# Two transformer layers: differential and latent attention, each with a gated FFN

A Trainium2 kernel in Tile, and a series of changes to it. Each change is traced through the code, then its result is given.

The kernel runs 256 tokens, as two tiles of 128, through differential attention, an FFN, latent attention and a second FFN, with norms and residual adds between them. Weights arrive by DMA in `wst`, or in `wr` for `unit`, are split into high and low parts in `whi` and `wlo`, and `mm3` forms each product with them on TensorE from three matmuls into a PSUM bank. `tr` keeps two PSUM banks throughout; the other six are `mm` in an attention stage, and four `mm` plus two `wp` in an FFN stage. In the FFN, `unit` multiplies a pair of hidden blocks by the output weights with seven products instead of eight, keeping running sums in `pa` and `pc` that `gather` carries with a sign into `y`; its steps are interleaved with the loads of the next block by `next(steps, None)`. Tile derives all waits and slot releases from the accesses to each tile.

## The inputs

The reference program's inputs, by name, type and shape:

~~~text
x: float32 [1, 256, 2048]
positions: int32 [1, 256]
norm_gains: float32 [2, 4, 2048]
diff_w_qkv: float32 [1, 2048, 6144]
diff_lambda: float32 [1, 4, 128]
diff_subln: float32 [1, 256]
diff_w_o: float32 [1, 2048, 2048]
mla_w_down: float32 [1, 2048, 1088]
mla_q_norm: float32 [1, 512]
mla_kv_norm: float32 [1, 512]
mla_w_uq: float32 [1, 512, 3072]
mla_w_ukv: float32 [1, 512, 4096]
mla_w_o: float32 [1, 2048, 2048]
ffn_w_in: float32 [2, 2048, 11264]
ffn_w_out: float32 [2, 5632, 2048]
~~~

## The kernel

This version passes the check below.

~~~python
import math
from contextlib import ExitStack
import concourse.bass as bass
import concourse.tile as tile
from concourse import mybir
from concourse.masks import make_identity
from concourse._compat import with_exitstack
F32 = mybir.dt.float32
F32R = mybir.dt.float32r
BF16 = mybir.dt.bfloat16
I32 = mybir.dt.int32
AF = mybir.ActivationFunctionType
ALU = mybir.AluOpType
AX = mybir.AxisListType
P = 128
SEQ = 256
NT = SEQ // P
D = 2048
KC = D // P
CW = 512
NCG = D // CW
FFN = 5632
NBLK = FFN // CW
EPS = 1e-6
DIFF_HEADS = 8
MLA_HEADS = 16
LAMBDA_INIT = 0.8 - 0.6 * math.exp(-0.3 * 0)
MASKED = -1e30
MAGIC = 12582912.0
TWO_PI_A = 6.28125
TWO_PI_B = 0.0019350051879882812
TWO_PI_C = 2.0 * math.pi - TWO_PI_A - TWO_PI_B
PI_BELOW = 3.1415925
@with_exitstack
def trunk_kernel(ctx: ExitStack, tc: tile.TileContext, a: dict):
    nc = tc.nc
    PSUM = bass.MemoryType.PSUM
    const = ctx.enter_context(tc.tile_pool(name="const", bufs=1))
    xpool = ctx.enter_context(tc.tile_pool(name="xpool", bufs=1))
    mid = ctx.enter_context(tc.tile_pool(name="mid", bufs=5))
    ypool = ctx.enter_context(tc.tile_pool(name="ypool", bufs=1))
    wst = ctx.enter_context(tc.tile_pool(name="wst", bufs=2))
    whi = ctx.enter_context(tc.tile_pool(name="whi", bufs=6))
    wlo = ctx.enter_context(tc.tile_pool(name="wlo", bufs=6))
    gp = ctx.enter_context(tc.tile_pool(name="gp", bufs=3))
    small = ctx.enter_context(tc.tile_pool(name="small", bufs=4))
    sb = ctx.enter_context(tc.tile_pool(name="sb", bufs=2))
    tr = ctx.enter_context(tc.tile_pool(name="tr", bufs=2, space=PSUM))
    mm = sba = wr = wp = None
    def attention_pools(stack):
        nonlocal mm, sba
        sba = stack.enter_context(tc.tile_pool(name="sba", bufs=2))
        mm = stack.enter_context(tc.tile_pool(name="mm", bufs=6, space=PSUM))
    def ffn_pools(stack):
        nonlocal mm, wr, wp
        wr = stack.enter_context(tc.tile_pool(name="wr", bufs=3))
        mm = stack.enter_context(tc.tile_pool(name="mm", bufs=4, space=PSUM))
        wp = stack.enter_context(tc.tile_pool(name="wp", bufs=2, space=PSUM))
    def load_split(src, shape, loads=1, parts=1):
        w = wst.tile([P] + shape, F32, tag="w", name="w")
        n = shape[0] // loads
        for i in range(loads):
            nc.sync.dma_start(w[:, i * n : (i + 1) * n], src[:, i * n : (i + 1) * n])
        return split_weight(w, shape, parts)
    def split_weight(w, shape, parts=1):
        both = []
        half = shape[0] // 2
        for h in range(2):
            hi = whi.tile([P, half] + shape[1:], F32R, tag="whi", name="whi")
            lo = wlo.tile([P, half] + shape[1:], F32R, tag="wlo", name="wlo")
            n = half // parts
            for i in range(parts):
                c = slice(i * n, (i + 1) * n)
                split_to(hi[:, c], lo[:, c], w[:, h * half + i * n : h * half + (i + 1) * n])
            both += [(hi[:, i], lo[:, i]) for i in range(half)]
        return both
    def mm3(out, lhs, rhs, first, last, more=False):
        lh, ll = lhs
        rh, rl = rhs
        nc.tensor.matmul(out, lh, rh, start=first, stop=False, skip_group_check=more)
        nc.tensor.matmul(out, lh, rl, start=False, stop=False, skip_group_check=more)
        nc.tensor.matmul(out, ll, rh, start=False, stop=last, skip_group_check=more)
    def split_to(hi, lo, src):
        nc.scalar.copy(hi, src)
        nc.vector.tensor_tensor(lo, src, hi.bitcast(F32), op=ALU.subtract)
    def transpose_split(hi, lo, src, gain):
        pt = tr.tile([P, CW], F32, tag="tr", name="pt")
        for j in range(4):
            nc.tensor.transpose(pt[:, j * P : (j + 1) * P], src[:, j * P : (j + 1) * P], ident)
        ptv = pt.rearrange("p (k t) -> p k t", k=4)
        if gain is None:
            split_to(hi, lo, ptv)
            return
        xg = sb.tile([P, 4, P], F32, tag="xn", name="xg")
        nc.vector.tensor_tensor(xg, ptv, gain.unsqueeze(2).broadcast_to([P, 4, P]), op=ALU.mult)
        split_to(hi, lo, xg)
    def rsqrt_mean(ss, n, name):
        ms = small.tile([P, 1], F32, tag="ms", name="ms")
        nc.gpsimd.tensor_scalar(ms, ss, 1.0 / n, EPS, op0=ALU.mult, op1=ALU.add)
        r = small.tile([P, 1], F32, tag=name, name=name)
        nc.gpsimd.tensor_tensor(r, ms, mhalf, op=ALU.pow)
        return r
    def gain_piece(row, cg):
        g = gp.tile([P, CW], F32, tag="g", name="g")
        nc.sync.dma_start(g, row[cg * CW : (cg + 1) * CW].partition_broadcast(P))
        return g
    def sumsq(src, out):
        junk = sb.tile([P, CW], BF16, tag="junk", name="junk", bufs=1)
        shape = list(src.shape)
        nc.scalar.activation(junk[:, : shape[1]], src, AF.Square, accum_out=out)
    clock = [0.0]
    pending = []
    def later(after, step):
        pending.append((clock[0] + after, len(pending), step))
    def tick(us):
        clock[0] += us
        while True:
            due = sorted(e for e in pending if e[0] <= clock[0] + 1e-6)
            if not due:
                return
            pending[pending.index(due[0])] = (math.inf, 0, None)
            due[0][2]()
    gT = const.tile([P, 72], F32, name="gT")
    ident = const.tile([P, P], F32, name="ident")
    make_identity(nc, ident)
    mhalf = const.tile([P, 1], F32, name="mhalf")
    nc.gpsimd.memset(mhalf, -0.5)
    x = xpool.tile([P, NT, D], F32, tag="x", name="x")
    xTh = xpool.tile([P, KC, SEQ], F32R, tag="xTh", name="xTh")
    xTl = xpool.tile([P, KC, SEQ], F32R, tag="xTl", name="xTl")
    def first_chunk(cg):
        for t in range(NT):
            xs = x[:, t, cg * CW : (cg + 1) * CW]
            nc.sync.dma_start(xs, a["x"][t * P : (t + 1) * P, cg * CW : (cg + 1) * CW])
            if cg == t == 0:
                nc.sync.dma_start(gT, a["gT"])
            ks = slice(cg * 4, cg * 4 + 4)
            ts_ = slice(t * P, (t + 1) * P)
            transpose_split(xTh[:, ks, ts_], xTl[:, ks, ts_], xs, gT[:, cg * 4 : cg * 4 + 4])
    def first_rstd():
        ss0 = small.tile([P, NT, NCG], F32, tag="ss", name="ss0")
        ones = sba.tile([P, P], F32, tag="krT", bufs=1, name="ones")
        nc.vector.memset(ones, 1.0)
        pt = tr.tile([P, CW], F32, tag="tr", name="ptr")
        rows = []
        for t in range(NT):
            for cg in range(NCG):
                sumsq(x[:, t, cg * CW : (cg + 1) * CW], ss0[:, t, cg : cg + 1])
            sst = small.tile([P, 1], F32, tag="sst", name="sst")
            nc.vector.reduce_sum(sst, ss0[:, t, :], axis=AX.X)
            r = rsqrt_mean(sst, D, "r0")
            rr = sba.tile([P, P], F32, tag="o", name="rr")
            nc.vector.tensor_scalar(rr, ones, r, None, op0=ALU.mult)
            nc.tensor.transpose(pt[:, t * P : (t + 1) * P], rr, ident)
            rows.append(r)
        cols = sb.tile([P, 2, SEQ], F32, tag="t2k", bufs=4, name="rcols")
        nc.vector.tensor_scalar(cols[:, 0, :], pt[:, :SEQ], float(P) ** -0.5, None, op0=ALU.mult)
        nc.vector.tensor_copy(cols[:, 1, :], pt[:, :SEQ])
        return rows, cols
    causal, ndist = [], []
    posq = const.tile([P, NT], F32, name="posq")
    subln = const.tile([P, 2 * P], F32, name="subln")
    coef = const.tile([P, 2], F32, name="coef")
    def attention_tables():
        posk_i = sb.tile([P, SEQ], I32, tag="xn", name="posk_i")
        nc.sync.dma_start(posk_i, a["positions"][0].partition_broadcast(P))
        posq_i = const.tile([P, NT], I32, name="posq_i")
        for t in range(NT):
            nc.sync.dma_start(
                posq_i[:, t : t + 1], a["positions"][0, t * P : (t + 1) * P].rearrange("(p o) -> p o", o=1)
            )
        posk = sb.tile([P, SEQ], F32, tag="xn", name="posk")
        nc.vector.tensor_copy(posk, posk_i)
        nc.vector.tensor_copy(posq, posq_i)
        for t in range(NT):
            c = const.tile([P, P * (t + 1)], F32, name=f"causal{t}")
            nc.gpsimd.memset(c, 0.0)
            nc.gpsimd.affine_select(
                out=c, in_=c, compare_op=ALU.is_ge, fill=MASKED, base=t * P,
                pattern=[[-1, P * (t + 1)]], channel_multiplier=1,
            )
            causal.append(c)
        for t in range(NT):
            nk = P * (t + 1)
            d = const.tile([P, nk], F32, name=f"ndist{t}")
            nc.vector.tensor_scalar(d, posk[:, :nk], posq[:, t : t + 1], None, op0=ALU.subtract)
            nc.vector.scalar_tensor_tensor(d, d, -1.0, d, op0=ALU.mult, op1=ALU.min)
            nc.vector.tensor_tensor(d, d, causal[t], op=ALU.add)
            ndist.append(d)
        nc.sync.dma_start(subln, a["diff_subln"][0].partition_broadcast(P))
        nc.vector.tensor_scalar(subln, subln, 1.0 - LAMBDA_INIT, None, op0=ALU.mult)
        ld = sb.tile([P, 2, 2, P], F32, tag="xn", name="ld")
        nc.sync.dma_start(
            ld.rearrange("p a b d -> p (a b d)"), a["diff_lambda"][0].rearrange("r d -> (r d)").partition_broadcast(P)
        )
        lp = sb.tile([P, 2, P], F32, tag="xn", name="lp")
        nc.vector.tensor_tensor(lp, ld[:, :, 0, :], ld[:, :, 1, :], op=ALU.mult)
        ls = small.tile([P, 2], F32, tag="ls", name="ls")
        nc.vector.reduce_sum(ls, lp, axis=AX.X)
        le = small.tile([P, 2], F32, tag="le", name="le")
        nc.scalar.activation(le, ls, AF.Exp)
        nc.vector.memset(coef[:, 0:1], 1.0)
        nc.vector.scalar_tensor_tensor(
            coef[:, 1:2], le[:, 1:2], -LAMBDA_INIT, le[:, 0:1], op0=ALU.add, op1=ALU.subtract
        )
    def trailing(n):
        return [(pc, t) for t in range(NT) for pc in range(n)]
    def post(y, ss, t, rstd_name, gi, hi, lo, layer_out=None):
        sst = small.tile([P, 1], F32, tag="sst", name="sst")
        nc.vector.reduce_sum(sst, ss[:, t, :], axis=AX.X)
        ry = rsqrt_mean(sst, D, "ry")
        if layer_out is None:
            ss2 = small.tile([P, NCG], F32, tag="ss2", name="ss2")
        for cg in range(NCG):
            xs = x[:, t, cg * CW : (cg + 1) * CW]
            nc.vector.scalar_tensor_tensor(xs, y[:, t, cg * CW : (cg + 1) * CW], ry, xs, op0=ALU.mult, op1=ALU.add)
            if layer_out is not None:
                nc.sync.dma_start(layer_out[t * P : (t + 1) * P, cg * CW : (cg + 1) * CW], xs)
                continue
            ks = slice(cg * 4, cg * 4 + 4)
            ts_ = slice(t * P, (t + 1) * P)
            transpose_split(hi[:, ks, ts_], lo[:, ks, ts_], xs, gT[:, (gi * 4 + cg) * 4 : (gi * 4 + cg) * 4 + 4])
            sumsq(xs, ss2[:, cg : cg + 1])
        if layer_out is not None:
            return None
        sst2 = small.tile([P, 1], F32, tag="sst2", name="sst2")
        nc.vector.reduce_sum(sst2, ss2, axis=AX.X)
        return rsqrt_mean(sst2, D, rstd_name)
    def out_proj(name, oT, i, first_tokens):
        y = ypool.tile([P, NT, D], F32, tag="y", name="y")
        ss = small.tile([P, NT, NCG], F32, tag="ss", name="ss")
        def evac(ps, t, cg, g):
            sumsq(ps, ss[:, t, cg : cg + 1])
            nc.vector.tensor_tensor(y[:, t, cg * CW : (cg + 1) * CW], ps, g, op=ALU.mult)
        def products(pss, cg, pcs):
            for pc in pcs:
                piece = load_split(a[name][cg, pc], [4, CW])
                for t in range(NT):
                    o_piece(pss[t], oT, piece, pc, t)
                tick(5.5)
        def sums():
            return [mm.tile([P, CW], F32, tag="mm", name="ps") for _ in range(NT)]
        pss = [sums(), sums()]
        for cg in range(2):
            products(pss[cg], cg, range(3))
        for cg in range(2):
            g = gain_piece(a["norm_gains"][i, 1], cg)
            products(pss[cg], cg, [3])
            for t in range(NT):
                evac(pss[cg][t], t, cg, g)
        ps = sums()
        products(ps, 2, range(4))
        g = gain_piece(a["norm_gains"][i, 1], 2)
        for t in range(NT):
            evac(ps[t], t, 2, g)
        ps = sums()
        g = gain_piece(a["norm_gains"][i, 1], 3)
        pieces = [load_split(a[name][3, pc], [4, CW]) for pc in range(4)]
        for pc, t in trailing(4):
            if (pc, t) == (3, 1):
                first_tokens(y, ss)
            o_piece(ps[t], oT, pieces[pc], pc, t)
            if pc == 3:
                evac(ps[t], t, 3, g)
        return y, ss
    def o_piece(ps, oT, piece, pc, t):
        for k in range(4):
            kc = pc * 4 + k
            oh, ol = oT[kc // 8]
            ts_ = slice(t * P, (t + 1) * P)
            mm3(
                ps, (oh[:, kc % 8, ts_], ol[:, kc % 8, ts_]), piece[k],
                kc == 0, kc == KC - 1,
            )
    def x_piece(ps, piece, kcs, t, n=None):
        for k, kc in enumerate(kcs):
            ts_ = slice(t * P, (t + 1) * P)
            mm3(ps, (xTh[:, kc, ts_], xTl[:, kc, ts_]), piece[k], kc == 0, kc == KC - 1)
    def diff_attention():
        oT = [
            (
                mid.tile([P, 8, SEQ], F32R, tag="mid", name="oTh"),
                mid.tile([P, 8, SEQ], F32R, tag="mid", name="oTl"),
            )
            for _ in range(2)
        ]
        heads = ypool.tile([P, 2, 8, SEQ], F32, tag="y", name="heads")
        vs = None
        for h in range(DIFF_HEADS):
            if h % 2 == 0:
                vs = heads[:, h // 2 % 2, 4:8, :].rearrange("p (t c) d -> p t (c d)", t=NT)
                pss = [mm.tile([P, CW], F32, tag="mm", name="ps") for _ in range(NT)]
                for pc in range(4):
                    if h == 0:
                        first_chunk(pc)
                    piece = load_split(a["wv"][h // 2, pc], [4, CW], *((4, 2) if h == pc == 0 else ()))
                    for t in range(NT):
                        x_piece(pss[t], piece, range(pc * 4, pc * 4 + 4), t)
                    if h == 0 and pc == 2:
                        attention_tables()
                    if h == 0 and pc == 3:
                        rows, cols = first_rstd()
                    if pc == 3:
                        for t in range(NT):
                            nc.scalar.mul(vs[:, t, :], pss[t], rows[t])
                    tick(5.5)
            qk = []
            for w in range(2):
                for s in range(2):
                    wt = load_split(a["wqk"][h, w, s], [KC, P])
                    ps = mm.tile([P, CW], F32, tag="mm", name="ps")
                    for kc in range(KC):
                        mm3(
                            ps[:, :SEQ], wt[kc], (xTh[:, kc, :], xTl[:, kc, :]),
                            kc == 0, kc == KC - 1,
                        )
                    qT = heads[:, h % 2, w * 2 + s, :]
                    nc.vector.tensor_tensor(qT, ps[:, :SEQ], cols[:, w, :], op=ALU.mult)
                    qk.append(qT)
                    tick(5.5)
            diff_head(h, qk[0:2], qk[2:4], vs[:, :, (h % 2) * 2 * P : (h % 2 + 1) * 2 * P], oT[h // 4])
        return oT
    def diff_head(h, qT, kT, v, oT):
        sc, pT, o = {}, {}, {}
        def scores():
            for t in range(NT):
                nk = P * (t + 1)
                ps = mm.tile([P, CW], F32, tag="mm", name="ps_s")
                for s in range(2):
                    nc.tensor.matmul(
                        ps[:, s * nk : (s + 1) * nk], qT[s][:, t * P : (t + 1) * P], kT[s][:, :nk],
                        start=True, stop=True,
                    )
                c = sba.tile([P, 2, nk], F32, tag=f"sc{t}", name="sc")
                nc.vector.scalar_tensor_tensor(
                    c, ndist[t].unsqueeze(1).broadcast_to([P, 2, nk]), 2.0 ** (-8.0 * (h + 1) / DIFF_HEADS),
                    ps[:, : 2 * nk].rearrange("p (s k) -> p s k", s=2), op0=ALU.mult, op1=ALU.add,
                )
                nm = small.tile([P, 2], F32, tag="nm", name="nm")
                nc.vector.tensor_reduce(nm, c, axis=AX.X, op=ALU.max, negate=True)
                l = small.tile([P, 2], F32, tag="l", name="l")
                for s in range(2):
                    nc.scalar.activation(
                        c[:, s, :], c[:, s, :], AF.Exp, bias=nm[:, s : s + 1], accum_out=l[:, s : s + 1]
                    )
                r = small.tile([P, 2], F32, tag="r", name="r")
                nc.vector.reciprocal(r, l)
                nc.vector.tensor_tensor(r, r, coef, op=ALU.mult)
                nc.vector.tensor_scalar(c[:, 1, :], c[:, 1, :], r[:, 1:2], None, op0=ALU.mult)
                nc.vector.scalar_tensor_tensor(
                    c[:, 0, :], c[:, 0, :], r[:, 0:1], c[:, 1, :], op0=ALU.mult, op1=ALU.add
                )
                sc[t] = c
        def transposes():
            pt = tr.tile([P, CW], F32, tag="tr", name="pt")
            for t in range(NT):
                for kb in range(t + 1):
                    at = t + kb
                    nc.tensor.transpose(pt[:, at * P : (at + 1) * P], sc[t][:, 0, kb * P : (kb + 1) * P], ident)
            pT[0] = sba.tile([P, 3 * P], F32, tag="pT", name="pT")
            nc.scalar.copy(pT[0], pt[:, : 3 * P])
        def values():
            for t in range(NT):
                po = mm.tile([P, CW], F32, tag="mm", name="po")
                for kb in range(t + 1):
                    at = t + kb
                    nc.tensor.matmul(
                        po[:, : 2 * P], pT[0][:, at * P : (at + 1) * P], v[:, kb, :], start=kb == 0, stop=kb == t
                    )
                so = small.tile([P, 1], F32, tag="so", name="so")
                sumsq(po[:, : 2 * P], so)
                ro = rsqrt_mean(so, 2 * P, "ro")
                o[t] = sba.tile([P, 2 * P], F32, tag="o", name="o")
                nc.vector.scalar_tensor_tensor(o[t], po[:, : 2 * P], ro, subln, op0=ALU.mult, op1=ALU.mult)
        def output():
            c = 2 * (h % 4)
            pt = tr.tile([P, CW], F32, tag="tr", name="pt")
            for t in range(NT):
                for j in range(2):
                    at = 2 * j + t
                    nc.tensor.transpose(pt[:, at * P : (at + 1) * P], o[t][:, j * P : (j + 1) * P], ident)
            split_to(oT[0][:, c : c + 2, :], oT[1][:, c : c + 2, :], pt.rearrange("p (k t) -> p k t", k=2))
        later(5.5, scores)
        later(16.5, transposes)
        later(22.0, values)
        later(27.5, output)
    PAIRS = [(b, b + 1) for b in range(0, NBLK - 1, 2)]
    def ffn(i, rstd, second_tokens, first_tokens, aside=None):
        win, wout = a[f"win{i}"], a[f"wout{i}"]
        y = ypool.tile([P, NT, D], F32, tag="y", name="y")
        ss = small.tile([P, NT, NCG], F32, tag="ss", name="ss")
        def block_in(blk, hidden):
            ps = {}
            for m in range(2):
                for t in range(NT):
                    ps[m, t] = mm.tile([P, CW], F32, tag="mm", name="ps")
                pieces = []
                for pc in range(4):
                    pieces.append(load_split(win[blk, m, pc], [4, CW]))
                    if blk or m:
                        for t in range(NT):
                            x_piece(ps[m, t], pieces[-1], range(pc * 4, pc * 4 + 4), t)
                        yield
                if not (blk or m):
                    for t in range(NT):
                        if t == 1:
                            second_tokens()
                        for pc in range(4):
                            x_piece(ps[m, t], pieces[pc], range(pc * 4, pc * 4 + 4), t)
            hs = []
            for t in range(NT):
                sg = sb.tile([P, CW], F32, tag="t2k", bufs=4, name="sg")
                nc.scalar.activation(sg, ps[0, t], AF.Silu, scale=rstd[t])
                h = sb.tile([P, CW], F32, tag="t2k", bufs=4, name="h")
                nc.vector.scalar_tensor_tensor(h, ps[1, t], rstd[t], sg, op0=ALU.mult, op1=ALU.mult)
                hs.append(h)
            for t in (1, 0):
                pt = tr.tile([P, CW], F32, tag="tr", name="pt")
                for j in range(4):
                    nc.tensor.transpose(pt[:, j * P : (j + 1) * P], hs[t][:, j * P : (j + 1) * P], ident)
                hidden(t, pt.rearrange("p (k t) -> p k t", k=4))
        def parts(name):
            both = mid.tile([P, 2, 2, 4, P], F32R, tag="mid", name=name)
            return [(both[:, j, 0], both[:, j, 1]) for j in range(2)]
        def split_part(part, src):
            split_to(part[0], part[1], src)
            return part
        def pair_operands():
            X, raw = {}, {}
            def first(t, pt):
                if t == 1:
                    raw[0] = sb.tile([P, 4, P], F32, tag="xn", name="h21")
                    nc.scalar.copy(raw[0], pt)
                    return
                X["A11"], X["S3"] = parts("A11_S3")
                split_part(X["A11"], pt)
                raw[1] = sb.tile([P, 4, P], F32, tag="xn", name="h11")
                nc.scalar.copy(raw[1], pt)
                s3 = sb.tile([P, 4, P], F32, tag="t2k", bufs=4, name="s3")
                nc.vector.tensor_tensor(s3, raw[1], raw[0], op=ALU.subtract)
                split_part(X["S3"], s3)
            def second(t, pt):
                if t == 1:
                    X["S1"], X["S2"] = parts("S1_S2")
                    X["A22"], X["A12"] = parts("A22_A12")
                    nc.vector.tensor_tensor(raw[0], pt, raw[0], op=ALU.subtract)
                    split_part(X["A22"], pt)
                    split_part(X["S1"], raw[0])
                    nc.vector.scalar_tensor_tensor(
                        raw[1], raw[0], -1.0, raw[1], op0=ALU.mult, op1=ALU.subtract
                    )
                    split_part(X["S2"], raw[1])
                    return
                X["S4"], _ = parts("S4")
                split_part(X["A12"], pt)
                nc.vector.scalar_tensor_tensor(raw[1], pt, -1.0, raw[1], op0=ALU.mult, op1=ALU.subtract)
                split_part(X["S4"], raw[1])
            return X, first, second
        def single_operands():
            A = {}
            def hidden(t, pt):
                A[t] = parts("h")[0]
                split_part(A[t], pt)
            return A, hidden
        def product(ps, lhs, rhs, more=False):
            for k in range(4):
                mm3(ps, (lhs[0][:, k], lhs[1][:, k]), rhs[k], not more and k == 0, k == 3, more)
        def unit(pair, X, cgs, first):
            (b1, b2), (n1, n2) = pair, cgs
            def raw(blk, cg):
                w = wr.tile([P, 4, CW], F32, tag="r", name="wr")
                nc.sync.dma_start(w, wout[blk, cg])
                return w
            def split(w):
                return split_weight(w, [4, CW])
            def add(into, w):
                nc.vector.tensor_tensor(into, into, w, op=ALU.add)
            def sums():
                return wp.tile([P, CW], F32, tag="wp", name="wp")
            def ys(t, cg):
                return y[:, t, cg * CW : (cg + 1) * CW]
            def gather(t, cg, ps, sign, fresh=False):
                if fresh:
                    nc.scalar.mul(ys(t, cg), ps, sign)
                else:
                    op = ALU.add if sign > 0 else ALU.subtract
                    nc.vector.tensor_tensor(ys(t, cg), ys(t, cg), ps, op=op)
            t1 = raw(b1, n1)
            pa = sums()
            product(pa, X["A11"], split(t1))
            gather(0, n1, pa, 1.0, first)
            yield
            t3 = raw(b1, n2)
            add(t1, t3)
            pc = sums()
            product(pc, X["S1"], split(t1))
            gather(1, n2, pc, -1.0, first)
            yield
            b22 = raw(b2, n2)
            add(t1, b22)
            product(pa, X["S2"], split(t1), more=True)
            gather(0, n2, pa, -1.0, first)
            yield
            product(pc, X["S4"], split(b22), more=True)
            gather(0, n2, pc, -1.0)
            yield
            add(t3, b22)
            product(pa, X["S3"], split(t3), more=True)
            gather(1, n2, pa, -1.0)
            yield
            b21 = raw(b2, n1)
            pc = sums()
            product(pc, X["A12"], split(b21))
            gather(0, n1, pc, 1.0)
            yield
            add(t1, b21)
            product(pa, X["A22"], split(t1), more=True)
            gather(1, n1, pa, 1.0, first)
            yield
        def plain_piece(ps, A, piece, t):
            product(ps, A[t], piece)
        def evac(ps, t, cg, g):
            ys = y[:, t, cg * CW : (cg + 1) * CW]
            yt = sb.tile([P, CW], F32, tag="t2k", bufs=4, name="yt")
            nc.vector.tensor_tensor(yt, ps, ys, op=ALU.add)
            sumsq(yt, ss[:, t, cg : cg + 1])
            nc.vector.tensor_tensor(ys, yt, g, op=ALU.mult)
        def drain(steps):
            for _ in steps:
                pass
        steps = iter(())
        waiting = None
        for blk in range(NBLK):
            if blk == NBLK - 1:
                A, hidden = single_operands()
            elif blk % 2 == 0:
                X, hidden, second = pair_operands()
            else:
                hidden = second
            for _ in block_in(blk, hidden):
                next(steps, None)
            drain(steps)
            if blk == 2 and aside is not None:
                aside()
            if blk % 2 == 1:
                waiting = (PAIRS[blk // 2], X, blk == 1)
                steps = unit(waiting[0], waiting[1], (0, 1), waiting[2])
            elif waiting is not None:
                steps = unit(waiting[0], waiting[1], (2, 3), waiting[2])
        last = NBLK - 1
        gains = {cg: gain_piece(a["norm_gains"][i, 3], cg) for cg in range(2)}
        next(steps)
        next(steps)
        piece = load_split(wout[last, 0], [4, CW])
        for t in range(NT):
            ps = mm.tile([P, CW], F32, tag="mm", name="ps")
            plain_piece(ps, A, piece, t)
            evac(ps, t, 0, gains[0])
        drain(steps)
        late = []
        for cg in range(1, NCG):
            if cg not in gains:
                gains[cg] = gain_piece(a["norm_gains"][i, 3], cg)
            piece = load_split(wout[last, cg], [4, CW])
            pool, tag = (mm, "mm") if cg < 3 else (wp, "wp")
            late.append((cg, piece, [pool.tile([P, CW], F32, tag=tag, name="ps") for _ in range(NT)]))
        for t in range(NT):
            for cg, piece, pss in late:
                if t == 1 and cg == NCG - 1:
                    first_tokens(y, ss)
                plain_piece(pss[t], A, piece, t)
                evac(pss[t], t, cg, gains[cg])
        return y, ss
    def rope_tables():
        invf = const.tile([P, 32], F32, name="invf")
        nc.sync.dma_start(invf, a["invf"].partition_broadcast(P))
        qscale = float(P + 64) ** -0.5
        tables = []
        for t in range(NT):
            ang = small.tile([P, 32], F32, tag="ang", name="ang")
            nc.vector.tensor_scalar(ang, invf, posq[:, t : t + 1], None, op0=ALU.mult)
            kf = small.tile([P, 32], F32, tag="kf", name="kf")
            nc.vector.tensor_scalar(kf, ang, 1.0 / (2.0 * math.pi), MAGIC, op0=ALU.mult, op1=ALU.add)
            nc.vector.tensor_scalar(kf, kf, -MAGIC, None, op0=ALU.add)
            for c in (TWO_PI_A, TWO_PI_B, TWO_PI_C):
                nc.vector.scalar_tensor_tensor(ang, kf, -c, ang, op0=ALU.mult, op1=ALU.add)
            nc.vector.tensor_scalar(ang, ang, PI_BELOW, -PI_BELOW, op0=ALU.min, op1=ALU.max)
            sin = const.tile([P, 32], F32, name=f"sin{t}")
            nc.scalar.activation(sin, ang, AF.Sin)
            half = small.tile([P, 32], F32, tag="kf", name="half")
            nc.scalar.activation(half, ang, AF.Sin, scale=0.5)
            cos = const.tile([P, 32], F32, name=f"cos{t}")
            nc.vector.tensor_tensor(cos, half, half, op=ALU.mult)
            nc.vector.tensor_scalar(cos, cos, -2.0, 1.0, op0=ALU.mult, op1=ALU.add)
            sinq = const.tile([P, 32], F32, name=f"sinq{t}")
            nc.vector.tensor_scalar(sinq, sin, qscale, None, op0=ALU.mult)
            cosq = const.tile([P, 32], F32, name=f"cosq{t}")
            nc.vector.tensor_scalar(cosq, cos, qscale, None, op0=ALU.mult)
            tables.append((sin, cos, sinq, cosq))
        return tables
    def rope(dst, src, sin, cos, n):
        s = sin.unsqueeze(1).broadcast_to([P, n, 32])
        c = cos.unsqueeze(1).broadcast_to([P, n, 32])
        x1, x2 = src[:, :, 0:32], src[:, :, 32:64]
        t1 = sba.tile([P, 8, 32], F32, tag="o", name="t1")
        t2 = sba.tile([P, 8, 32], F32, tag="pT", name="t2")
        nc.vector.tensor_tensor(t1[:, :n], x1, c, op=ALU.mult)
        nc.vector.tensor_tensor(t2[:, :n], x2, s, op=ALU.mult)
        nc.vector.tensor_tensor(dst[:, :, 0:32], t1[:, :n], t2[:, :n], op=ALU.subtract)
        t3 = sba.tile([P, 8, 32], F32, tag="o", name="t3")
        t4 = sba.tile([P, 8, 32], F32, tag="pT", name="t4")
        nc.vector.tensor_tensor(t3[:, :n], x2, c, op=ALU.mult)
        nc.vector.tensor_tensor(t4[:, :n], x1, s, op=ALU.mult)
        nc.vector.tensor_tensor(dst[:, :, 32:64], t3[:, :n], t4[:, :n], op=ALU.add)
    def mla(rstd, tables, second_tokens):
        qscale = float(P + 64) ** -0.5
        cols = [0, 364, 726, 1088]
        c = [mid.tile([P, 1088], F32, tag="mid", name="c") for _ in range(NT)]
        cT2 = ypool.tile([P, 2, 8, SEQ], F32R, tag="y", name="cT2")
        cT = (cT2[:, 0], cT2[:, 1])
        def latent(t, at):
            src = c[t][:, at * CW : (at + 1) * CW]
            so = small.tile([P, 1], F32, tag="so", name="so")
            sumsq(src, so)
            r = rsqrt_mean(so, CW, "rc")
            cn = sb.tile([P, CW], F32, tag="xn", name="cn")
            nc.vector.tensor_scalar(cn, src, r, None, op0=ALU.mult)
            ks = slice(at * 4, at * 4 + 4)
            ts_ = slice(t * P, (t + 1) * P)
            transpose_split(cT[0][:, ks, ts_], cT[1][:, ks, ts_], cn, gT[:, 64 + at * 4 : 68 + at * 4])
        for j in range(3):
            n = cols[j + 1] - cols[j]
            pss = [mm.tile([P, CW], F32, tag="mm", name="ps") for _ in range(NT)]
            pieces = []
            for pc in range(4):
                pieces.append(load_split(a[f"wdown{j}"][pc], [4, n]))
                if j == 1:
                    for t in range(NT):
                        x_piece(pss[t][:, :n], pieces[-1], range(pc * 4, pc * 4 + 4), t)
            for t in range(NT):
                if j == 0 and t == 1:
                    second_tokens()
                if j != 1:
                    for pc in range(4):
                        x_piece(pss[t][:, :n], pieces[pc], range(pc * 4, pc * 4 + 4), t)
                nc.scalar.mul(c[t][:, cols[j] : cols[j + 1]], pss[t][:, :n], rstd[t])
            if j == 1:
                for t in range(NT):
                    latent(t, 0)
        for t in range(NT):
            latent(t, 1)
        v = xpool.tile([P, NT, D], F32, tag="xTh", name="v")
        qr2 = xpool.tile([P, 2, 8, SEQ], F32, tag="xTl", name="qr2")
        qr = [qr2[:, e] for e in range(2)]
        for e in range(2):
            z = slice(64, 128) if e == 0 else slice(0, 64)
            nc.vector.memset(qr[e][z], 0.0)
        def c_piece(ps, piece, at, t, n):
            for k in range(4):
                ts_ = slice(t * P, (t + 1) * P)
                mm3(
                    ps, (cT[0][:, at * 4 + k, ts_], cT[1][:, at * 4 + k, ts_]),
                    piece[k], k == 0, k == 3,
                )
        vp = [load_split(a["wuv"][cg], [4, CW]) for cg in range(2)]
        for t in range(NT):
            for cg in range(2):
                ps = mm.tile([P, CW], F32, tag="mm", name="ps")
                c_piece(ps, vp[cg], 0, t, CW)
                nc.scalar.copy(v[:, t, cg * CW : (cg + 1) * CW], ps)
        for cg in range(2, 4):
            piece = load_split(a["wuv"][cg], [4, CW])
            for t in range(NT):
                ps = mm.tile([P, CW], F32, tag="mm", name="ps")
                c_piece(ps, piece, 0, t, CW)
                nc.scalar.copy(v[:, t, cg * CW : (cg + 1) * CW], ps)
        krT = sba.tile([P, SEQ], F32, tag="krT", name="krT", bufs=1)
        ptk = tr.tile([P, CW], F32, tag="tr", name="ptk")
        for t in range(NT):
            sin, cos, sinq, cosq = tables[t]
            kr = sb.tile([P, 2, 64], F32, tag="xn", name="kr")
            src = c[t][:, 1024:1088].unsqueeze(1)
            rope(kr[:, 0:1, :], src, sin, cos, 1)
            nc.vector.tensor_copy(kr[:, 1, :], kr[:, 0, :])
            nc.tensor.transpose(ptk[:, t * P : (t + 1) * P], kr.rearrange("p a b -> p (a b)"), ident)
        nc.vector.tensor_copy(krT, ptk[:, :SEQ])
        for cg in range(2):
            piece = load_split(a["wuqr"][cg], [4, CW])
            qrs = []
            for t in range(NT):
                sin, cos, sinq, cosq = tables[t]
                ps = mm.tile([P, CW], F32, tag="mm", name="ps")
                c_piece(ps, piece, 1, t, CW)
                qro = sb.tile([P, 8, 64], F32, tag="xn", name="qro")
                rope(qro, ps.rearrange("p (h d) -> p h d", d=64), sinq, cosq, 8)
                pt = tr.tile([P, CW], F32, tag="tr", name="pt")
                flat = qro.rearrange("p h d -> p (h d)")
                for j in range(4):
                    nc.tensor.transpose(pt[:, j * P : (j + 1) * P], flat[:, j * P : (j + 1) * P], ident)
                ptv = pt.rearrange("p (j t) -> p j t", j=4)
                for e in range(2):
                    z = slice(0, 64) if e == 0 else slice(64, 128)
                    nc.scalar.copy(qr[e][z, cg * 4 : cg * 4 + 4, t * P : (t + 1) * P], ptv[z])
        oT = [
            (
                mid.tile([P, 8, SEQ], F32R, tag="mid", name="oTh"),
                mid.tile([P, 8, SEQ], F32R, tag="mid", name="oTl"),
            )
            for _ in range(2)
        ]
        def up(wt, hh, at):
            ps = mm.tile([P, CW], F32, tag="mm", name="ps")
            for k in range(4):
                mm3(
                    ps[:, :SEQ], (wt[hh][0][:, k, :], wt[hh][1][:, k, :]),
                    (cT[0][:, at * 4 + k, :], cT[1][:, at * 4 + k, :]), k == 0, k == 3,
                )
            return ps
        for hg in range(4):
            wq = load_split(a["wuqn"][hg], [4, 4, P])
            wk = load_split(a["wukn"][hg], [4, 4, P])
            for pr in range(2):
                qn = sb.tile([P, 2, SEQ], F32, tag="t2k", bufs=4, name="qn")
                kn = sb.tile([P, 2, SEQ], F32, tag="t2k", bufs=4, name="kn")
                for e in range(2):
                    ps = up(wq, pr * 2 + e, 1)
                    nc.scalar.mul(qn[:, e], ps[:, :SEQ], qscale)
                tick(2.8)
                for e in range(2):
                    ps = up(wk, pr * 2 + e, 0)
                    nc.vector.tensor_copy(kn[:, e], ps[:, :SEQ])
                tick(2.8)
                mla_pair(hg * 2 + pr, qn, kn, qr, krT, v, oT)
        return oT
    def mla_pair(hp, qn, kn, qr, krT, v, oT):
        sc, pT = {}, {}
        def scores():
            for t in range(NT):
                nk = P * (t + 1)
                ps = mm.tile([P, CW], F32, tag="mm", name="ps_s")
                for e in range(2):
                    o = ps[:, e * nk : (e + 1) * nk]
                    ts_ = slice(t * P, (t + 1) * P)
                    nc.tensor.matmul(o, qn[:, e, ts_], kn[:, e, :nk], start=True, stop=False)
                    nc.tensor.matmul(o, qr[e][:, hp, ts_], krT[:, :nk], start=False, stop=True)
                c = sba.tile([P, 2, nk], F32, tag=f"sc{t}", name="sc")
                nc.vector.tensor_tensor(
                    c, ps[:, : 2 * nk].rearrange("p (s k) -> p s k", s=2),
                    causal[t].unsqueeze(1).broadcast_to([P, 2, nk]), op=ALU.add,
                )
                nm = small.tile([P, 2], F32, tag="nm", name="nm")
                nc.vector.tensor_reduce(nm, c, axis=AX.X, op=ALU.max, negate=True)
                l = small.tile([P, 2], F32, tag="l", name="l")
                for e in range(2):
                    nc.scalar.activation(
                        c[:, e, :], c[:, e, :], AF.Exp, bias=nm[:, e : e + 1], accum_out=l[:, e : e + 1]
                    )
                r = small.tile([P, 2], F32, tag="r", name="r")
                nc.vector.reciprocal(r, l)
                for e in range(2):
                    nc.vector.tensor_scalar(c[:, e, :], c[:, e, :], r[:, e : e + 1], None, op0=ALU.mult)
                sc[t] = c
        def transposes():
            for e in range(2):
                pt = tr.tile([P, CW], F32, tag="tr", name="pt")
                for t in range(NT):
                    for kb in range(t + 1):
                        at = t + kb
                        nc.tensor.transpose(
                            pt[:, at * P : (at + 1) * P], sc[t][:, e, kb * P : (kb + 1) * P], ident
                        )
                pT[e] = sba.tile([P, 3 * P], F32, tag="pT", name="pT")
                nc.vector.tensor_copy(pT[e], pt[:, : 3 * P])
        def values():
            for e in range(2):
                head = hp * 2 + e
                po = mm.tile([P, CW], F32, tag="mm", name="po")
                vs = slice(head * P, (head + 1) * P)
                nc.tensor.matmul(po[:, :SEQ], v[:, 0, vs], pT[e][:, :SEQ], start=True, stop=False)
                nc.tensor.matmul(po[:, P:SEQ], v[:, 1, vs], pT[e][:, SEQ : 3 * P], start=False, stop=True)
                oh, ol = oT[head // 8]
                split_to(oh[:, head % 8, :], ol[:, head % 8, :], po[:, :SEQ])
        later(2.8, scores)
        later(11.2, transposes)
        later(14.0, values)
    rstd, tables = {}, []
    def boundary(gi):
        seen = []
        def first_tokens(y, ss):
            nonlocal xTh, xTl
            xTh = xpool.tile([P, KC, SEQ], F32R, tag="xTh", name="xTh")
            xTl = xpool.tile([P, KC, SEQ], F32R, tag="xTl", name="xTl")
            seen.extend((y, ss))
            with tc.high_priority(100):
                rstd[0] = post(y, ss, 0, "rs0", gi, xTh, xTl)
        def second_tokens():
            with tc.high_priority(100):
                rstd[1] = post(seen[0], seen[1], 1, "rs1", gi, xTh, xTl)
        return first_tokens, second_tokens
    def finish(y, ss):
        post(y, ss, 0, "", None, None, None, layer_out=a["out"])
    first, second = boundary(1)
    with ExitStack() as stage:
        attention_pools(stage)
        out_proj("wo0", diff_attention(), 0, first)
    first, second_before = boundary(2), second
    with ExitStack() as stage:
        ffn_pools(stage)
        ffn(0, rstd, second_before, first[0], lambda: tables.extend(rope_tables()))
    second_before = first[1]
    first, second = boundary(3)
    with ExitStack() as stage:
        attention_pools(stage)
        out_proj("wo1", mla(rstd, tables, second_before), 1, first)
    with ExitStack() as stage:
        ffn_pools(stage)
        y, ss = ffn(1, rstd, second, finish)
        post(y, ss, 1, "", None, None, None, layer_out=a["out"])
def _layout(inputs):
    import numpy as np
    g = {k: np.asarray(v) for k, v in inputs.items()}
    out = {
        "x": g["x"].reshape(SEQ, D),
        "positions": g["positions"],
        "norm_gains": g["norm_gains"],
        "diff_lambda": g["diff_lambda"],
        "diff_subln": g["diff_subln"],
        "invf": (10000.0 ** (-np.arange(0, 64, 2) / 64)).astype(np.float32),
    }
    gT = [g["norm_gains"][i, j].reshape(KC, P) for i in range(2) for j in (0, 2)]
    gT += [g[k].reshape(4, P) for k in ("mla_kv_norm", "mla_q_norm")]
    out["gT"] = np.concatenate(gT).T
    w = g["diff_w_qkv"][0]
    out["wqk"] = w[:, :4096].reshape(KC, P, 2, 8, 2, P).transpose(3, 2, 4, 1, 0, 5)
    out["wv"] = w[:, 4096:].reshape(4, 4, P, 4, CW).transpose(3, 0, 2, 1, 4)
    out["wo0"] = g["diff_w_o"][0].reshape(4, 4, P, 4, CW).transpose(3, 0, 2, 1, 4)
    out["wo1"] = g["mla_w_o"][0].reshape(4, 4, P, 4, CW).transpose(3, 0, 2, 1, 4)
    w = g["mla_w_down"][0]
    w = np.concatenate([w[:, 512:1024], w[:, :512], w[:, 1024:]], axis=1).reshape(4, 4, P, 1088)
    for j, (lo, hi) in enumerate(((0, 364), (364, 726), (726, 1088))):
        out[f"wdown{j}"] = w[..., lo:hi].transpose(0, 2, 1, 3)
    w = g["mla_w_uq"][0].reshape(4, P, 16, 192)
    out["wuqn"] = w[..., :P].reshape(4, P, 4, 4, P).transpose(2, 1, 3, 0, 4)
    out["wuqr"] = w[..., P:].reshape(4, P, 2, CW).transpose(2, 1, 0, 3)
    w = g["mla_w_ukv"][0].reshape(4, P, 16, 256)
    out["wukn"] = w[..., :P].reshape(4, P, 4, 4, P).transpose(2, 1, 3, 0, 4)
    out["wuv"] = w[..., P:].reshape(4, P, 4, CW).transpose(2, 1, 0, 3)
    for i in range(2):
        out[f"win{i}"] = g["ffn_w_in"][i].reshape(4, 4, P, 2, NBLK, CW).transpose(4, 3, 0, 2, 1, 5)
        out[f"wout{i}"] = g["ffn_w_out"][i].reshape(NBLK, 4, P, NCG, CW).transpose(0, 3, 2, 1, 4)
    return {k: np.ascontiguousarray(v) for k, v in out.items()}
def kernel(**inputs):
    import concourse.bacc as bacc
    from concourse.bass_utils import run_bass_kernel_spmd as run
    nc = bacc.Bacc("TRN2", target_bir_lowering=False, num_devices=1, dynamic_dma_scratch_size=1024)
    arrays, aps = {}, {}
    for name, v in _layout(inputs).items():
        arrays[f"in_{name}"] = v
        aps[name] = nc.dram_tensor(f"in_{name}", v.shape, mybir.dt.from_np(v.dtype), kind="ExternalInput").ap()
    aps["out"] = nc.dram_tensor("out_0", (SEQ, D), F32, kind="ExternalOutput").ap()
    with tile.TileContext(nc, schedule_with_timeline_sim=True) as tc:
        trunk_kernel(tc, aps)
    r = run(nc, [arrays], core_ids=[0])
    return r.results[0]["out_0"].reshape(1, SEQ, D)
~~~

## The check

Each version is built for the chip and then run in the instruction-level simulator with its race detector on. The run must end, and the outputs must be finite and agree with the reference within bounds. A version can fail by a data race (a PSUM bank conflict among them), a semaphore race, a deadlock, NaN or inf, wrong values, a read of memory that it has not written, or a refusal by the build. The simulator fills memory that was never written with NaN and refuses most reads of bytes that still belong to an earlier tile. Tile gives a tile its slot at its first write; tiles of one tag take their slots in the order in which the code first writes them, while other ready work may be reordered; a deadlock over slots is found when the kernel is built.

## Change 1, to the kernel above

~~~diff
--- before.py
+++ after.py
@@ -256,7 +256,7 @@
         ps = sums()
         g = gain_piece(a["norm_gains"][i, 1], 3)
         pieces = [load_split(a[name][3, pc], [4, CW]) for pc in range(4)]
-        for pc, t in trailing(4):
+        for pc, t in [(0, 0), (0, 1)] + [(pc, t) for t in range(NT) for pc in range(1, 4)]:
             if (pc, t) == (3, 1):
                 first_tokens(y, ss)
             o_piece(ps[t], oT, pieces[pc], pc, t)
@@ -407,6 +407,7 @@
                             second_tokens()
                         for pc in range(4):
                             x_piece(ps[m, t], pieces[pc], range(pc * 4, pc * 4 + 4), t)
+            yield
             hs = []
             for t in range(NT):
                 sg = sb.tile([P, CW], F32, tag="t2k", bufs=4, name="sg")
~~~

The last column group of `out_proj` uses piece 0 for both token tiles before the other pieces, and `block_in` yields once more before its activations. Two things are to be checked: whether the `whi` and `wlo` slots for `pieces` come free in the order the matmuls need, and whether the ninth `next(steps, None)` per block leaves the order of `unit` steps and `hidden` valid.

Each `load_split` of shape `[4, CW]` writes two `whi` and two `wlo` tiles, so `pieces` needs eight of each with `bufs=6`. Pieces 0 to 2 fill the slots, and piece 3 waits for a release. The new list begins with (0, 0) and (0, 1), the only readers of piece 0, and neither needs piece 3. Piece 0's slots come free, piece 3 is split, and (3, 0) and (3, 1) follow. Each `ps[t]` still begins at `kc == 0`, ends at `kc == KC - 1` and has its own bank; `first_tokens` still comes after `evac` of tile 0.

`block_in` now yields nine times. In blocks 0 and 1 `steps` is `iter(())`. Later, `unit` has seven yields: calls one to seven stop there, the eighth runs off its end, and the ninth returns `None` and emits nothing.

All seven products are thus emitted before `hidden` runs. `first` then needs one `mid` tile beside the four of the old `X`, five in `bufs=5`; `second` writes only after the second unit of that `X`.

Verdict: it passes the check.

Result: the version passed the check.

## Change 2, to the kernel above

~~~diff
--- before.py
+++ after.py
@@ -498,10 +498,10 @@
             yield
             b22 = raw(b2, n2)
             add(t1, b22)
-            product(pa, X["S2"], split(t1), more=True)
+            product(pa, X["S2"], split(t1), False)
             gather(0, n2, pa, -1.0, first)
             yield
-            product(pc, X["S4"], split(b22), more=True)
+            product(pc, X["S4"], split(b22), False)
             gather(0, n2, pc, -1.0)
             yield
             add(t3, b22)
~~~

The `S2` and `S4` products now run with `more` false, so each begins with a `start=True` matmul and keeps the group check. Two things are to be checked: whether `pa` still contains the `A11` product when the gathers after `S2`, `S3` and `A22` read it, and whether `gather(0, n2, pc, -1.0)` reads the sum of the `S1` and `S4` products.

`pa` receives `A11`, then `S2`, `S3` and `A22`, and only `A11` is meant to have `start=True`. With `more` false, `not more and k == 0` is true for the first `S2` matmul. It clears the bank's bits and overwrites all 512 columns, so the `A11` product is lost there, after `gather(0, n1, pa, 1.0, first)` had read it. `S3` and `A22` still add. `gather(0, n2, pa, -1.0, first)` reads `S2` alone, `gather(1, n2, pa, -1.0)` reads `S2` plus `S3`, and the last gather reads those plus `A22`. All three lack `A11`.

`pc` contains `S1` when `S4` begins. The first `S4` matmul likewise has `start=True` and replaces `S1`, so `gather(0, n2, pc, -1.0)` reads `S4` alone.

The earlier groups ended with `stop=True`, and each new `start=True` opens a proper group, so the group check accepts them. Four of the seven gathers of every unit put short sums into `y`, and only the comparison of values shows it.

Verdict: it gives wrong values.

Result: the version gave wrong values.

~~~text
output 0 (1, 256, 2048): relative error 7.440e-01 (under 2e-2 is asked for); farthest at (0, 70, 909): 9.330793380737305 for -0.5146427154541016
~~~

## Change 3, to the kernel above

~~~diff
--- before.py
+++ after.py
@@ -487,7 +487,7 @@
                     nc.vector.tensor_tensor(ys(t, cg), ys(t, cg), ps, op=op)
             t1 = raw(b1, n1)
             pa = sums()
-            product(pa, X["A11"], split(t1))
+            product(pa, X["A11"], split(t1), True)
             gather(0, n1, pa, 1.0, first)
             yield
             t3 = raw(b1, n2)
~~~

The `A11` product, the first into the `pa` tile that `unit` has just taken from `sums()`, now runs with `more=True`, so it issues no `start=True`. Two things are to be checked: whether its first matmul overwrites what the `wp` slot of `pa` held before, and whether the later `S2`, `S3` and `A22` sums in `pa` contain only this unit's products.

`pa = sums()` in the first `unit` of the first FFN is the first tile of `wp`. Of the 8 PSUM banks, `tr` holds 2 and the attention stage's `mm` held 6, so `wp` lies on two banks that stage used for its sums, such as those that `out_proj` takes with `mm.tile([P, CW], F32, tag="mm", name="ps")`. Their matmuls set written bits, and the `evac` reads on ScalarE and VectorE cleared none. With `more=True` the first `A11` matmul has `start=False`; under a set bit it adds, and to add it must read the old sum. No write through `pa` has happened yet, so those bytes belong to the earlier `ps` tile, and the simulator refuses the read. `skip_group_check=True` only keeps the group rule quiet.

`S2`, `S3` and `A22` are called with `more=True` as well, so no matmul on `pa` in the whole unit clears the bank. All four gathers from `pa` would contain the attention sum besides this unit's products; the first `A11` matmul is met before any of them.

Verdict: it reads memory that it has not written, or goes out of bounds.

Result: the version read memory that it had not written, or went out of bounds.

~~~text
RuntimeError: Attempt to read data for psum tensor wp_4664 (id: 128) accessed memory that's potentially conflicting with
  - ps_3582 (line 242, id: 102)
~~~
